# A change to a kernel

A Trainium2 kernel in Tile. Each change is traced through the code before it is run; then its result is given, and at the end why.

## The inputs

From the reference program:

~~~python
D_MODEL = 1024
BATCH = 1
SEQ = 256
DEPTH = 2
GRID_W = 64
CTX_LEN = 256
N_HEADS = 8
N_KV_HEADS = 2
HEAD_DIM = 128
Q_PER_KV = N_HEADS // N_KV_HEADS
ROPE_THETA = 10000.0
Q_BLOCK = 128
GLA_HEADS = 4
GLA_DK = D_MODEL // 2 // GLA_HEADS
GLA_DV = D_MODEL // GLA_HEADS
GLA_RANK = 16
GLA_TAU = 16.0
GLA_CHUNK = 64
CONV_CH = D_MODEL
CONV_WIDTH = 31
D_FF = -(-8 * D_MODEL // (3 * 256)) * 256
ALPHA = (2.0 * DEPTH) ** 0.25
BETA = (8.0 * DEPTH) ** -0.25
NORM_EPS = 1e-6
ATT_Q = N_HEADS * HEAD_DIM
ATT_KV = N_KV_HEADS * HEAD_DIM
GLA_K = GLA_HEADS * GLA_DK
GLA_V = GLA_HEADS * GLA_DV
N_BRANCH = 3
MEM_SPLITS = (ATT_KV, ATT_KV, GLA_K, GLA_V, 2 * GLA_RANK)
REST_SPLITS = (ATT_Q, GLA_K, GLA_V, 2 * CONV_CH, N_BRANCH * D_MODEL)
MEM_COLS = sum(MEM_SPLITS)
IN_COLS = MEM_COLS + sum(REST_SPLITS)
kernel_name = 'hybrid_gla_conformer_gqa_diffusion_trunk'
_drawn_inputs = setup_inputs
def setup_inputs(seed: int = 0) -> dict:
    key = jax.random.key(seed)
    ks = jax.random.split(key, 27)
    def nrm(i, shape, scale):
        return jax.random.normal(ks[i], shape, jnp.float32) * scale
    D = D_MODEL
    L = DEPTH
    return {
        'x': nrm(0, (BATCH, SEQ, D), 1.0),
        'c': nrm(1, (BATCH, D), 1.0),
        'ctx': nrm(2, (BATCH, CTX_LEN, D), 1.0),
        'c_ctx': nrm(3, (D,), 1.0),
        'w_ada': nrm(4, (L, D, 6 * D), 0.3 * D ** -0.5),
        'b_ada': nrm(5, (L, 6 * D), 0.02),
        'w_in': nrm(6, (L, D, IN_COLS), D ** -0.5),
        'q_norm': 1.0 + nrm(7, (L, HEAD_DIM), 0.02),
        'k_norm': 1.0 + nrm(8, (L, HEAD_DIM), 0.02),
        'w_att_o': nrm(9, (L, ATT_Q, D), ATT_Q ** -0.5),
        'gla_w_a2': nrm(10, (L, 2, GLA_RANK, GLA_K), GLA_RANK ** -0.5),
        'gla_b_a': nrm(11, (L, 2, GLA_K), 0.5),
        'gla_norm': 1.0 + nrm(12, (L, GLA_DV), 0.02),
        'w_gla_o': nrm(13, (L, GLA_V, D), GLA_V ** -0.5),
        'conv_w_dw': nrm(14, (L, CONV_WIDTH, 1, CONV_CH), CONV_WIDTH ** -0.5),
        'conv_b_dw': nrm(15, (L, CONV_CH), 0.02),
        'conv_ln_g': 1.0 + nrm(16, (L, CONV_CH), 0.02),
        'conv_ln_b': nrm(17, (L, CONV_CH), 0.02),
        'w_conv_o': nrm(18, (L, CONV_CH, D), CONV_CH ** -0.5),
        'w_out': nrm(19, (L, D, D), BETA * D ** -0.5),
        'ln1_g': 1.0 + nrm(20, (L, D), 0.02),
        'ln1_b': nrm(21, (L, D), 0.02),
        'w_ff_gate': nrm(22, (L, D, D_FF), D ** -0.5),
        'w_ff_up': nrm(23, (L, D, D_FF), D ** -0.5),
        'w_ff_down': nrm(24, (L, D_FF, D), BETA * D_FF ** -0.5),
        'ln2_g': 1.0 + nrm(25, (L, D), 0.02),
        'ln2_b': nrm(26, (L, D), 0.02),
    }
def setup_inputs(seed=0):
    import zlib
    import numpy as np
    out = dict(_drawn_inputs(seed))
    spreads = {}
    factors = {'ctx': 8.0,
     'c_ctx': 8.0,
     'b_ada': 6.691,
     'q_norm': 8.0,
     'k_norm': 8.0,
     'w_att_o': 7.242,
     'gla_w_a2': 8.0,
     'gla_b_a': 8.0,
     'gla_norm': 28.108,
     'conv_b_dw': 8.0,
     'conv_ln_g': 29.324,
     'conv_ln_b': 28.357}
    for name, (base, spread) in spreads.items():
        noise = np.random.default_rng([zlib.crc32(name.encode()), seed]).standard_normal(out[name].shape)
        drawn = base * np.exp(spread * noise) if base else spread * noise
        out[name] = jnp.asarray(drawn.astype(out[name].dtype))
    for name, factor in factors.items():
        out[name] = (out[name] * factor).astype(out[name].dtype)
    return out
~~~

## The kernel

This version passes the check below. Parts that the changes do not touch are left out, as marked.

~~~python
import math
import numpy as np
import concourse.bacc as bacc
import concourse.bass as bass
import concourse.tile as tile
from concourse import mybir
from concourse.bass_utils import run_bass_kernel_spmd
from concourse.masks import make_identity
F32 = mybir.dt.float32
F32R = mybir.dt.float32r
U8 = mybir.dt.uint8
BF16 = mybir.dt.bfloat16
AF = mybir.ActivationFunctionType
ALU = mybir.AluOpType
AX = mybir.AxisListType
DEPTH = 2
D = 1024
KC = 8
NH = 8
HD = 128
GH = 4
CW = 31
DFF = 2816
FC = DFF // 128
ALPHA = (2.0 * DEPTH) ** 0.25
EPS = 1e-6
QSCALE = 128 ** -0.5
CONV_LAG = (2500, 2500)
NX_GLU, NX_FF = 2, 3
LEVELS = (1, 2, 4, 8, 16, 32, 64)
OFF = {1: 0, 2: 256, 4: 384, 8: 448, 16: 480, 32: 496, 64: 504, 128: 508}
NSUM = 510
FM_KG, FM_QG, FM_R, FM_GA, FM_GG, FM_GATE = 0, 4, 8, 16, 24, 32
C_TAP, C_CB, C_CG, C_CBETA, C_BA, C_GN, C_QN, C_KN, NCOL = 0, 248, 256, 264, 272, 280, 282, 283, 284
def cap(t, off, dims):
    a = t[:]
    return bass.AP(tensor=a.tensor, offset=a.offset + off, ap=[list(a.ap[0])] + [list(d) for d in dims])
def win(y, sel, off):
    return cap(y, sel.start * 271 + off, [[271, sel.stop - sel.start], [1, 256]])
class Trunk:
    BUFS = dict(hl=32, y=8, qt=8, kv=2, g=6, raw=3, whi=3, wlo=2, t4=4, tA=3, tB=5, pt=2, S=4, h1=4, sm=32, st=6,
                mc=3, half=1, cacc=1, jk=1)
    def __init__(self, nc, tc, I, O, pool, psum, cpool):
        self.nc, self.tc, self.I, self.O = nc, tc, I, O
        self.pool, self.psum, self.cpool = pool, psum, cpool
        self.n = 0
        self.fenced = self.lastmm = None
        self.bg = []
    def nm(self, s):
        self.n += 1
        return f"{s}_{self.n}"
    def T(self, tag, shape, dt=F32, name=None):
        return self.pool.tile(shape, dt, tag=tag, bufs=self.BUFS[tag], name=self.nm(name or tag))
    def PS(self, tag, shape=(128, 512)):
        return self.psum.tile(list(shape), F32, tag=tag, bufs=dict(mm=4, tr=2, sd=2)[tag], name=self.nm(tag))
    def step(self, n=1):
        for _ in range(n):
            for g in self.bg[:2]:
                try:
                    next(g)
                except StopIteration:
                    self.bg.remove(g)
    def rstd(self, out, in_, mul, add, n):
        nc = self.nc
        t = self.T("sm", [128, 4])
        if mul is None:
            nc.gpsimd.tensor_scalar(out=t[:, :n], in0=in_, scalar1=add, scalar2=None, op0=ALU.add)
        else:
            nc.gpsimd.tensor_scalar(out=t[:, :n], in0=in_, scalar1=mul, scalar2=add, op0=ALU.mult, op1=ALU.add)
        nc.gpsimd.tensor_tensor(out=out, in0=t[:, :n], in1=self.mhalf.to_broadcast([128, n]), op=ALU.pow)
    def split(self, hi, lo, src, eng=None):
        nc = self.nc
        nc.scalar.activation(out=hi, in_=src, func=AF.Copy)
        (eng or nc.vector).tensor_tensor(out=lo, in0=src, in1=hi.bitcast(F32), op=ALU.subtract)
    def wload(self, src, n=1024):
        nc, tc = self.nc, self.tc
        with tc.high_priority(offset=3000):
            raw = self.T("raw", [128, 1024])
            nc.sync.dma_start(out=raw[:, :n], in_=src)
            hi = self.T("whi", [128, 1024], F32R)
            lo = self.T("wlo", [128, 1024], F32R)
            self.split(hi[:, :n], lo[:, :n], raw[:, :n])
        return hi, lo
    def mm(self, *a, **k):
        i = self.nc.tensor.matmul(*a, **k)
        if self.fenced is not None:
            self.tc.add_manual_dep(i.ins, self.fenced, mybir.DependencyInfo(
                mybir.DependencyClass.NoSync, mybir.DependencyReason.DATA), reason="order")
            self.fenced = None
        self.lastmm = i.ins.name
    def fence(self):
        self.fenced = self.lastmm
    def mm3(self, ps, w, xs, first, last):
        (wh, wl), (xh, xl) = w, xs
        mm = self.mm
        mm(ps, wh, xh, start=first, stop=False)
        mm(ps, wh, xl, start=False, stop=False)
        mm(ps, wl, xh, start=False, stop=last)
    def fm(self, src, ps, mov, m=128):
        hi, lo = self.wload(src, KC * m)
        for k in range(KC):
            s = slice(k * m, (k + 1) * m)
            self.mm3(ps, (hi[:, s], lo[:, s]), mov[k], k == 0, k == KC - 1)
    def tm(self, srcs, stat, tiles, ncol=512, pss=None):
        pss = [self.PS("mm") for _ in tiles]
        nk = 2 * len(srcs)
        for j, src in enumerate(srcs):
            hi, lo = self.wload(src, 2 * ncol)
            for i, t in enumerate(tiles):
                for kk in range(2):
                    k = 2 * j + kk
                    s = slice(kk * ncol, (kk + 1) * ncol)
                    xh, xl = stat(t, k)
                    mm = self.mm
                    o = pss[i][:, :ncol]
                    mm(o, xh, hi[:, s], start=(k == 0), stop=False)
                    mm(o, xh, lo[:, s], start=False, stop=False)
                    mm(o, xl, hi[:, s], start=False, stop=(k == nk - 1))
            self.step()
        return pss
    def consts(self):
        nc, I, cp = self.nc, self.I, self.cpool
        def C(name, shape, dt=F32):
            return cp.tile(shape, dt, name=name)
# ... lines 125 to 137 left out
    def load_consts(self):
        nc, I = self.nc, self.I
        mf = self.T("t4", [128, len(LEVELS), 128], name="mf")
        nc.sync.dma_start(out=mf, in_=I["masks"])
        nc.vector.tensor_copy(self.masks, mf)
    def layer_consts(self, l):
        nc, I = self.nc, self.I
        cols = self.cpool.tile([128, NCOL], F32, tag="cols", bufs=1, name=self.nm("cols"))
# ... lines 146 to 150 left out
        nc.sync.dma_start(out=qk, in_=I["qknorm"][l].unsqueeze(0).to_broadcast([128, 2, 128]))
        cs = self.T("tB", [128, 2, 2, 128], name="cs")
        nc.sync.dma_start(out=cs, in_=I["cossin"])
        self.rope = [self.T("tA", [128, 2, 2, 128], name="rope") for _ in range(2)]
# ... lines 155 to 158 left out
    def silu_c(self):
        nc = self.nc
        c = self.T("tB", [128, KC, 32])
        nc.sync.dma_start(out=c, in_=self.I["cc"])
        t = self.T("tB", [128, KC, 32])
        nc.scalar.activation(out=t, in_=c, func=AF.Tanh, scale=0.5)
        nc.vector.tensor_scalar(out=t, in0=t, scalar1=0.5, scalar2=0.5, op0=ALU.mult, op1=ALU.add)
        nc.vector.tensor_tensor(out=self.sc, in0=t, in1=c, op=ALU.mult)
    def ada_gen(self, l, r, res):
        nc, I = self.nc, self.I
        ps = self.PS("mm")
        for k in range(KC):
            for hf in range(2):
# ... lines 172 to 174 left out
                for g in range(2):
                    gg = 2 * hf + g
                    nc.tensor.matmul(ps[32 * gg:32 * gg + 32, :], self.sc[:, k, :], raw[:, g * 512:(g + 1) * 512],
                                     start=(k == 0), stop=(k == KC - 1))
            yield
        b = self.T("tB", [128, 512])
        nc.sync.dma_start(out=b, in_=I["b_ada"][l, r])
        m = self.T("tB", [128, 512])
        nc.vector.tensor_tensor(out=m, in0=ps, in1=b, op=ALU.add)
        tr = self.PS("tr", (128, 4, 128))
# ... lines 185 to 205 left out
        yield
    def stats(self, st):
        nc = self.nc
        mv = self.T("sm", [128, 2])
        nc.vector.bn_aggr(out=mv, in_=st)
        rs = self.T("sm", [128, 1])
        self.rstd(rs, mv[:, 1:2], None, EPS, 1)
        return mv, rs
    def modulate(self, xn, s, shc, scc, h, col):
        nc = self.nc
        for k2 in range(0, KC, 2):
# ... lines 217 to 221 left out
            for kk in range(2):
# ... lines 223 to 225 left out
                nc.scalar.activation(out=hi[:, a], in_=tr[:, kk, :], func=AF.Identity,
                                     scale=scc[:, k:k + 1], bias=shc[:, k:k + 1])
                t = self.T("h1", [128, 256], name="mt")
                nc.vector.tensor_scalar(out=t, in0=tr[:, kk, :], scalar1=scc[:, k:k + 1], scalar2=shc[:, k:k + 1],
                                        op0=ALU.mult, op1=ALU.add)
                nc.vector.tensor_tensor(out=lo[:, a], in0=t, in1=hi[:, a].bitcast(F32), op=ALU.subtract)
    def k_proc(self, t, ps, rope):
        nc = self.nc
        ss = self.T("sm", [128, 2])
        for v in range(2):
            jk = self.T("jk", [128, 128], BF16)
            nc.scalar.activation(out=jk, in_=ps[:, v * 128:(v + 1) * 128], func=AF.Square,
                                 accum_out=ss[:, v:v + 1])
        rk = self.T("sm", [128, 2])
        self.rstd(rk, ss, 1.0 / HD, EPS, 2)
        nc.scalar.activation(out=self.v[:, t, :], in_=ps[:, 256:512], func=AF.Copy)
        kn = self.T("h1", [128, 2, 128], name="kn")
        nc.vector.tensor_tensor(out=kn, in0=ps[:, :256].rearrange("p (v d) -> p v d", v=2),
                                in1=rk.unsqueeze(2).to_broadcast([128, 2, 128]), op=ALU.mult)
        if rope:
            kr = self.T("h1", [128, 2, 128], name="kr")
            self.roped(kn, kr, self.rope[1][:, t], 2, nc.gpsimd)
            kn = kr
        tr = self.PS("tr", (128, 2, 128))
        for v in range(2):
            nc.tensor.transpose(tr[:, v, :], kn[:, v, :], self.ident)
        nc.scalar.activation(out=self.kT[:, :, t * 128:(t + 1) * 128], in_=tr, func=AF.Copy,
                             scale=1.0 if rope else self.col[:, C_KN:C_KN + 1])
    def roped(self, x, c, tab, n, eng):
        eng.tensor_tensor(out=c, in0=x, in1=tab[:, 0:1, :].to_broadcast([128, n, 128]), op=ALU.mult)
        eng.tensor_tensor(out=x, in0=x, in1=tab[:, 1:2, :].to_broadcast([128, n, 128]), op=ALU.mult)
        sw = x.rearrange("p n (i two) -> p n i two", two=2)
        cw = c.rearrange("p n (i two) -> p n i two", two=2)
        eng.tensor_tensor(out=cw, in0=cw, in1=sw[:, :, :, ::-1], op=ALU.add)
    def q_proc(self, t, n, ps, rope):
        nc = self.nc
        ss = self.T("sm", [128, 4])
        for h in range(4):
            jk = self.T("jk", [128, 128], BF16)
            nc.scalar.activation(out=jk, in_=ps[:, h * 128:(h + 1) * 128], func=AF.Square,
                                 accum_out=ss[:, h:h + 1])
        sc = self.cpool.tile([128, 4], F32, tag="qsc", bufs=16, name=self.nm("qsc"))
        self.rstd(sc, ss, None, HD * EPS, 4)
        pv = ps.rearrange("p (h d) -> p h d", h=4)
        qr = self.T("tB", [128, 4, 128], name="qr")
        if rope:
            self.roped(pv, qr, self.rope[0][:, t], 4, nc.vector)
        else:
            nc.scalar.activation(out=qr, in_=pv, func=AF.Copy)
        tr = self.PS("tr", (128, 4, 128))
        for h in range(4):
            nc.tensor.transpose(tr[:, h, :], qr[:, h, :], self.ident)
        qT = self.T("qt", [128, 4, 128], name="qT")
        nc.scalar.activation(out=qT, in_=tr, func=AF.Copy, scale=1.0 if rope else self.col[:, C_QN:C_QN + 1])
        self.qT[(t, n)] = (qT, sc)
    def attend(self, st, n, oa, ntok):
        nc = self.nc
        ko = 0 if st == 0 else 256
        nk = 512 - ko
        nkc = nk // 128
        for hh in range(4):
            h = 4 * n + hh
            for tt in range(2):
                t = 2 * st + tt
                qT, sc = self.qT[(t, n)]
                ps = self.PS("sd")
                nc.tensor.matmul(ps[:, :nk], qT[:, hh, :], self.kT[:, n, ko:512], start=True, stop=True)
                mx = self.T("sm", [128, 1])
                nc.vector.tensor_reduce(out=mx, in_=ps[:, :nk], op=ALU.max, axis=AX.X)
                nb = self.T("sm", [128, 1])
                nc.vector.scalar_tensor_tensor(out=nb, in0=mx, scalar=-1.0, in1=sc[:, hh:hh + 1],
                                               op0=ALU.mult, op1=ALU.mult)
                P = self.T("tA", [128, 512], name="P")
                sm = self.T("sm", [128, 1])
                nc.scalar.activation(out=P[:, :nk], in_=ps[:, :nk], func=AF.Exp, scale=sc[:, hh:hh + 1], bias=nb,
                                     accum_out=sm)
                ri = self.T("sm", [128, 1])
                nc.vector.reciprocal(out=ri, in_=sm)
                nc.vector.tensor_scalar(out=P[:, :nk], in0=P[:, :nk], scalar1=ri, scalar2=None, op0=ALU.mult)
                tr = self.PS("tr", (128, 4, 128))
                for c in range(nkc):
                    nc.tensor.transpose(tr[:, c, :], P[:, c * 128:(c + 1) * 128], self.ident)
                pt = self.T("pt", [128, 4, 128], name="pt")
                nc.scalar.activation(out=pt[:, :nkc], in_=tr[:, :nkc, :], func=AF.Copy)
                po = self.PS("sd", (128, 128))
                for c in range(nkc):
                    nc.tensor.matmul(po, self.v[:, ko // 128 + c, n * 128:(n + 1) * 128],
                                     pt[:, c, :], start=(c == 0), stop=(c == nkc - 1))
                cpg = 512 // ntok
                hi, lo = oa[h // cpg]
                a = (h % cpg) * 256 + t * 128
                self.split(hi[:, a:a + 128], lo[:, a:a + 128], po)
            yield
    def gla_prep(self, h):
        nc = self.nc
        ea = self.T("t4", [128, 2, 512], name="ea")
        sums = [self.T("t4", [128, 2, NSUM], name="sums") for _ in range(2)]
        w2 = self.T("h1", [128, 2, 128], name="w2")
        nc.sync.dma_start(out=w2[:32], in_=self.I["w2"][self.l, h])
        for d in range(2):
            ps = self.PS("sd")
            nc.tensor.matmul(ps, w2[:32, d, :], self.glrT, start=True, stop=True)
            b = self.col[:, C_BA + d * 4 + h:C_BA + d * 4 + h + 1]
            nc.scalar.activation(out=ea[:, d, :], in_=ps, func=AF.Abs, bias=b)
            for s in range(2):
                nc.vector.tensor_scalar(out=sums[s][:, d, 0:256], in0=ps[:, s * 256:(s + 1) * 256], scalar1=b,
                                        scalar2=0.0, op0=ALU.add, op1=ALU.min)
        nc.scalar.activation(out=ea, in_=ea, func=AF.Exp, scale=-1.0)
        nc.scalar.activation(out=ea, in_=ea, func=AF.Ln, bias=1.0)
        for s in (1, 0):
            g = sums[s][:, :, 0:256]
            nc.vector.tensor_tensor(out=g, in0=g, in1=ea[:, :, s * 256:(s + 1) * 256], op=ALU.subtract)
            for lev in LEVELS:
                a, n = OFF[lev], 256 // lev
                nc.vector.tensor_tensor(out=sums[s][:, :, a + n:a + n + n // 2], in0=sums[s][:, :, a:a + n:2],
                                        in1=sums[s][:, :, a + 1:a + n:2], op=ALU.add)
            nc.scalar.activation(out=sums[s], in_=sums[s], func=AF.Exp, scale=1.0 / 16)
        return sums
    def gla_head(self, h, kq, vg, og, last):
        nc = self.nc
        W = 256
        E = self.gla_prep(h)
        yield
        X, at = {}, {}
        order = (1, 0)
        for s in order:
            X[s] = self.T("t4", [128, 4, W], name="X")
            nc.scalar.activation(out=cap(X[s], W, [[2 * W, 2], [1, W]]),
                                 in_=kq[s][:, 0:1, :].to_broadcast([128, 2, W]), func=AF.Copy)
            if last and s == 1:
                continue
            nc.vector.tensor_tensor(out=cap(X[s], 2 * W, [[-2 * W, 2], [1, W]]), in0=E[s][:, :, 0:W],
                                    in1=kq[s][:, 1:2, :].to_broadcast([128, 2, W]), op=ALU.mult)
            at[s] = self.T("h1", [128, 2, 128], name="at")
            ps = self.PS("sd", (128, 2, 128))
            for c in range(2):
                a = slice(c * 128, (c + 1) * 128)
                nc.tensor.matmul(ps[:, c, :], kq[s][:, 0, a], kq[s][:, 1, a], start=True, stop=True)
            nc.vector.tensor_tensor(out=at[s], in0=ps, in1=self.diag2.unsqueeze(1).to_broadcast([128, 2, 128]),
                                    op=ALU.mult)
        yield
        for i, lev in enumerate(LEVELS):
            nb = W // (2 * lev)
            for s in order:
                full = not (last and s == 1)
                if full:
                    ps = self.PS("sd", (128, 2, 128))
                    dims = [[2 * W + lev, 2], [1, lev]]
                    if 64 // lev > 1:
                        dims = [[2 * lev, 64 // lev]] + dims
                    if lev == 1:
                        kk = kq[s][:, 0, :]
                    else:
                        kk = self.T("h1", [128, W], name="kk")
# ... lines 380 to 401 left out
            if i % 2:
                yield
        S = {}
        for s in order:
            need = [(0, 0), (1, 1)] if s == 0 else [(0, 0), (0, 1), (1, 1), (1, 0)]
            tr = self.PS("tr", (128, 4, 128))
            for i, (d, c) in enumerate(need):
                nc.tensor.transpose(tr[:, i, :], X[s][:, 1 + 2 * d, c * 128:(c + 1) * 128], self.ident)
            kt = self.T("tB", [128, 4, 128], name="kt")
            nc.scalar.activation(out=kt[:, :len(need)], in_=tr[:, :len(need)], func=AF.Copy)
            before = {}
            if s == 0:
                before[(0, 0)], before[(1, 1)] = S[0], S[1]
            for r in range(len(need) // 2):
                up = self.PS("sd", (128, 2, 256))
                for d in range(2):
                    i = r if d == 0 else len(need) // 2 + r
                    c = need[i][1]
                    nc.tensor.matmul(up[:, d, :], kt[:, i, :], vg[s][:, c, :], start=True, stop=True)
                    new = self.T("S", [128, 256], name="S")
                    old = before.get((d, c))
                    if old is None:
                        nc.scalar.activation(out=new, in_=up[:, d, :], func=AF.Copy)
                    else:
# ... lines 426 to 431 left out
                    else:
                        S[d] = new
            yield
            if last and s == 1:
                continue
            tr = self.PS("tr", (128, 2, 2, 128))
            for c in range(2):
                a = slice(c * 128, (c + 1) * 128)
                ps = self.PS("sd")
                ops = [(at[s][:, c, :], vg[s][:, c, :])]
                for d in range(2):
                    if before.get((d, c)) is not None:
                        ops.append((X[s][:, 2 - 2 * d, a], before[(d, c)]))
                for i, (l, r) in enumerate(ops):
                    nc.tensor.matmul(ps[:, :256], l, r, start=(i == 0), stop=(i == len(ops) - 1))
                on = self.T("h1", [128, 256], name="on")
# ... lines 448 to 450 left out
                self.rstd(rs, ss, 1.0 / 256, EPS, 1)
                nc.scalar.activation(out=on, in_=ps[:, :256], func=AF.Copy, scale=rs)
                for e in range(2):
                    nc.tensor.transpose(tr[:, e, c, :], on[:, e * 128:(e + 1) * 128], self.ident)
            for e in range(2):
                o = og[2 * h + e] if not last else og[h]
                a = slice(s * W, (s + 1) * W) if not last else slice(e * W, (e + 1) * W)
                nc.scalar.activation(out=o[:, a], in_=tr[:, e].rearrange("p c t -> p (c t)"), func=AF.Copy,
                                     scale=self.hcol[:, C_GN + e:C_GN + e + 1])
            yield
    def conv_gen(self, ys, grp, ntok, hl):
        nc = self.nc
        cpg = 512 // ntok
        y = ys[grp]
        for ci in range(cpg):
            k = grp * cpg + ci
            tap = lambda t: self.hcol[:, C_TAP + k * CW + t:C_TAP + k * CW + t + 1]
            cb = self.col[:, C_CB + k:C_CB + k + 1]
            sel = slice(0, 2) if cpg == 1 else slice(ci, ci + 1)
            n = 2 if cpg == 1 else 1
            acc = self.T("cacc", [128, n, 256], name="acc")
            nc.vector.tensor_scalar(out=acc, in0=win(y, sel, 0), scalar1=tap(0), scalar2=cb,
                                    op0=ALU.mult, op1=ALU.add)
            order = [t for t in range(1, CW) if t != 15] + [15]
            for i, t in enumerate(order):
                out = win(y, sel, 15) if t == 15 else acc
                nc.vector.scalar_tensor_tensor(out=out, in0=win(y, sel, t), scalar=tap(t), in1=acc,
                                               op0=ALU.mult, op1=ALU.add)
                if i % 8 == 7:
                    yield
            yv = win(y, sel, 15)
            if k == 0:
                nc.gpsimd.tensor_copy(self.csum_v(ntok), yv)
            else:
                nc.gpsimd.tensor_tensor(out=self.csum_v(ntok), in0=self.csum_v(ntok), in1=yv, op=ALU.add)
            yield
    def csum_v(self, ntok):
        return self.csum.rearrange("p (s t) -> p s t", t=256)[:, :ntok // 256, :]
    def conv_fin(self, ys, ntok, hl):
        nc = self.nc
        cpg = 512 // ntok
        ng = KC // cpg
# ... lines 493 to 545 left out
    def post_load(self, t, xsrc):
        u = [self.T("hl", [128, 512], name="u") for _ in range(2)]
        for n in range(2):
            self.nc.sync.dma_start(out=u[n], in_=xsrc[t][:, n * 512:(n + 1) * 512])
        return u, self.T("st", [128, 2, 6])
    def post_a(self, us, n, ps, fs, gate):
        nc = self.nc
        u, st = us
        t1 = self.T("tB", [128, 512], name="pt1")
        nc.vector.scalar_tensor_tensor(out=t1, in0=ps, scalar=fs, in1=gate[:, n * 512:(n + 1) * 512], op0=ALU.mult, op1=ALU.mult)
        nc.vector.scalar_tensor_tensor(out=u[n], in0=u[n], scalar=ALPHA, in1=t1, op0=ALU.mult, op1=ALU.add)
        nc.vector.bn_stats(out=st[:, n, :], in_=u[n])
    def post_b(self, t, us, ln, xdst, nxt):
        nc = self.nc
        u, st = us
        mv, rs = self.stats(st)
        st = self.T("st", [128, 2, 6])
        for n in range(2):
            a = slice(n * 512, (n + 1) * 512)
            nc.vector.tensor_scalar(out=u[n], in0=u[n], scalar1=mv[:, 0:1], scalar2=rs,
                                    op0=ALU.subtract, op1=ALU.mult)
            nc.vector.tensor_tensor(out=u[n], in0=u[n], in1=ln[0][:, a], op=ALU.mult)
            nc.vector.tensor_tensor(out=u[n], in0=u[n], in1=ln[1][:, a], op=ALU.add)
            nc.sync.dma_start(out=xdst[t][:, a], in_=u[n])
            if nxt is not None:
                nc.vector.bn_stats(out=st[:, n, :], in_=u[n])
        if nxt is None:
            return
        mv, rs = self.stats(st)
        xn = [self.T("tB", [128, 512], name="xn") for _ in range(2)]
        for n in range(2):
            nc.vector.tensor_scalar(out=xn[n], in0=u[n], scalar1=mv[:, 0:1], scalar2=rs,
                                    op0=ALU.subtract, op1=ALU.mult)
        nxt[t] = xn
    def out_phase(self, srcs, stat, tiles, fs, l, lni, xsrc, xdst, nxt):
        nc, I = self.nc, self.I
        ln = []
        for i in range(2):
            b = self.T("t4", [128, 1024], name="lnb")
            nc.sync.dma_start(out=b, in_=I["lnrows"][l, 2 * lni + i].unsqueeze(0).to_broadcast([128, 1024]))
            ln.append(b)
        for st in range(len(tiles) // 2):
            ts = tiles[2 * st:2 * st + 2]
            gate = self.T("t4", [128, 1024], name="gate")
            nc.sync.dma_start(out=gate, in_=self.grow[2 * l + lni][st:st + 1, :].to_broadcast([128, 1024]))
            us = {t: self.post_load(t, xsrc) for t in ts}
            for n in range(2):
                pss = self.tm(srcs[n], stat, ts)
                for i, t in enumerate(ts):
                    self.post_a(us[t], n, pss[i], fs, gate)
                    if n == 1:
                        self.post_b(t, us[t], ln, xdst, nxt)
    def run(self):
        nc, tc, I, O = self.nc, self.tc, self.I, self.O
        self.consts()
        xn = {}
        for t in range(4):
            x = [self.T("hl", [128, 512], name="x0") for _ in range(2)]
            st = self.T("st", [128, 2, 6])
            for n in range(2):
                nc.sync.dma_start(out=x[n], in_=I["x"][t][:, n * 512:(n + 1) * 512])
                nc.vector.bn_stats(out=st[:, n, :], in_=x[n])
            mv, rs = self.stats(st)
            for n in range(2):
                nc.vector.tensor_scalar(out=x[n], in0=x[n], scalar1=mv[:, 0:1], scalar2=rs, op0=ALU.subtract,
                                        op1=ALU.mult)
            xn[t] = x
# ... lines 613 to 617 left out
        for _ in self.ada_gen(0, 0, mod):
# ... lines 619 to 625 left out
    def layer(self, l, xn, mod, x0, x1, x2, mgd):
        nc, tc, I = self.nc, self.tc, self.I
        last = l == DEPTH - 1
        tiles = [0, 1] if last else [0, 1, 2, 3]
        ntok = 128 * len(tiles)
        cpg = 512 // ntok
        ng = KC // cpg
        self.l = l
        self.layer_consts(l)
        ada = []
        def step(n=1):
            if ada:
                try:
                    next(ada[0])
                except StopIteration:
                    ada.pop(0)
            self.step(n)
        def movs(units):
            return [(units[k // cpg][0][:, (k % cpg) * ntok:(k % cpg + 1) * ntok],
                     units[k // cpg][1][:, (k % cpg) * ntok:(k % cpg + 1) * ntok])
                    for k in range(len(units) * cpg)]
        def group(src, g, mov, sl=None):
            ps = self.PS("mm")
            for ci in range(cpg):
                if sl is None:
                    self.fm(src(g * cpg + ci), ps[:, ci * ntok:(ci + 1) * ntok], mov)
                else:
                    self.fm(src(g * cpg + ci), ps[:, sl], [(a[:, sl], b[:, sl]) for a, b in mov])
                step()
            return ps
        def staged(first, total, prep, body):
            if last:
                prep(0)
                for g in range(total):
                    body(g, slice(0, 512), None)
                return
            for st in range(2):
                prep(st)
                for g in range(first):
                    sl = slice(st * 256, st * 256 + 256)
                    body(g, sl, sl)
            for g in range(first, total):
                body(g, slice(0, 512), None)
        def pair(tag="hl"):
            return self.T(tag, [128, 512], F32R, name="hi"), self.T(tag, [128, 512], F32R, name="lo")
        wfm = lambda base: (lambda c: I["wfm"][l, base + c])
        h = [pair() for _ in range(KC)]
        mc = mod.pop((l, 0))
        def prep1(s):
            self.modulate([xn.pop(2 * s), xn.pop(2 * s + 1)], s, mc[:, s * 16:s * 16 + 8],
                          mc[:, s * 16 + 8:s * 16 + 16], lambda k: h[k], lambda k: s * 256)
        hx = [(a[:, :ntok], b[:, :ntok]) for a, b in h]
        stat = lambda t, k: (h[k][0][:, t * 128:(t + 1) * 128], h[k][1][:, t * 128:(t + 1) * 128])
        ys = []
        hl_cv = []
        self.csum = self.cpool.tile([128, 512], F32, tag="csum", bufs=1, name=self.nm("csum"))
        def glu(g, sl, only):
            pg = group(wfm(FM_GG), g, hx, only)
            ss = slice(sl.start // 256, sl.stop // 256)
            v = lambda t: t.rearrange("p (s t) -> p s t", t=256)[:, ss, :]
            th = self.T("tA", [128, 512], name="gth")
            nc.scalar.activation(out=th[:, sl], in_=pg[:, sl], func=AF.Tanh, scale=0.5)
            pa = group(wfm(FM_GA), g, hx, only)
            if len(ys) <= g:
                y = self.T("y", [128, 557], name="y")
                nc.gpsimd.memset(cap(y, 0, [[271, 3], [1, 15]]), 0.0)
                ys.append(y)
            nc.vector.scalar_tensor_tensor(out=win(ys[g], ss, 15), in0=v(th), scalar=1.0, in1=v(pa),
                                           op0=ALU.add, op1=ALU.mult)
            if sl.stop == 512:
                with tc.high_priority(offset=-CONV_LAG[l]):
                    for _ in self.conv_gen(ys, g, ntok, hl_cv):
                        pass
        staged(NX_GLU, ng, prep1, glu)
        if last:
            prep1(1)
        self.kT = self.T("kv", [128, 2, 512], name="kT")
        self.v = self.T("kv", [128, 4, 256], name="v")
        pss = self.tm([I["wkv"][l, j] for j in range(4)], stat, [0, 1, 2, 3])
        for t in range(4):
            self.k_proc(t, pss[t], t < 2)
        pg = self.PS("mm")
        self.fm(I["wglr"][l], pg[:32, :], h, m=32)
        self.glrT = self.cpool.tile([32, 512], F32, tag="glrT", bufs=1, name=self.nm("glrT"))
        nc.scalar.activation(out=self.glrT, in_=pg[:32, :], func=AF.Copy)
        og = [self.T("qt", [128, 512], name="og") for _ in range(ng)]
        heads = []
        def gla_in(hd):
            self.fence()
            kq = [self.T("g", [128, 2, 256], name="kq") for s in range(2)]
            vg = [self.T("g", [128, 2, 256], name="vg") for s in range(2)]
            ps = self.PS("mm")
            self.fm(I["wfm"][l, FM_KG + hd], ps, h)
            for s in range(2):
                nc.scalar.activation(out=kq[s][:, 0, :], in_=ps[:, s * 256:(s + 1) * 256], func=AF.Copy)
            step()
            ps = self.PS("mm")
            self.fm(I["wfm"][l, FM_QG + hd], ps[:, :ntok], hx)
            for s in range(ntok // 256):
                nc.scalar.activation(out=kq[s][:, 1, :], in_=ps[:, s * 256:(s + 1) * 256], func=AF.Copy, scale=QSCALE)
            step()
            pss = [self.PS("mm") for _ in range(4)]
            mm = self.mm
            for j in range(2):
                hi, lo = self.wload(I["wvg"][l, hd, j])
                for t in range(4):
                    o = pss[t][:, :256]
                    for kk in range(4):
                        k = 4 * j + kk
                        s = slice(kk * 256, (kk + 1) * 256)
                        xh, xl = stat(t, k)
                        mm(o, xh, hi[:, s], start=(k == 0), stop=False)
                        mm(o, xh, lo[:, s], start=False, stop=False)
                        mm(o, xl, hi[:, s], start=False, stop=(k == KC - 1))
                step()
            for t in range(4):
                nc.scalar.activation(out=vg[t // 2][:, t % 2, :], in_=pss[t][:, :256], func=AF.Copy)
            g = self.gla_head(hd, kq, vg, og, last)
            self.bg.append(g)
            heads.append(g)
        attn = []
        gla_in(0)
        self.qT = {}
        oa = [pair() for _ in range(ng)]
        for n in range(2):
            pss = self.tm([I["wq"][l, n, j] for j in range(4)], stat, tiles)
            for i, t in enumerate(tiles):
                self.q_proc(t, n, pss[i], t < 2)
            for st in range(ntok // 256):
                a = self.attend(st, n, oa, ntok)
                self.bg.append(a)
                attn.append(a)
        def branch(i, src, wy, gates, mid=None):
            mov = movs(src)
            out = []
            for g in range(ng):
                if mid and g == ng // 2:
                    mid()
                if gates is None:
                    pg = group(wfm(FM_GATE + 8 * (0, 2, 1)[i]), g, hx)
                    th = self.T("tA", [128, 512], name="tg")
                    nc.scalar.activation(out=th, in_=pg, func=AF.Tanh, scale=0.5)
                else:
                    th = gates[g]
                if i:
                    old = self.T("pt", [128, 512], name="mgold")
                    nc.sync.dma_start(out=old, in_=mgd[i - 1][g])
                py = group(lambda c: I["wbr"][l, wy, c], g, mov)
                p = self.T("tB", [128, 512], name="mgp")
                nc.vector.scalar_tensor_tensor(out=p, in0=th, scalar=1.0, in1=py, op0=ALU.add, op1=ALU.mult)
                if i:
                    nc.gpsimd.tensor_tensor(out=p, in0=p, in1=old, op=ALU.add)
                if i < 2:
                    nc.sync.dma_start(out=mgd[i][g], in_=p)
                else:
                    hi, lo = pair()
                    self.split(hi, lo, p)
                    out.append((hi, lo))
            return out
        def finish(gens):
            while any(g in self.bg for g in gens):
                self.step()
        gla_in(1)
        finish(attn)
        ada.append(self.ada_gen(l, 1, mod))
        fin = self.conv_fin(ys, ntok, hl_cv)
        self.bg.append(fin)
        def mid():
            finish(heads[:1])
            gla_in(2)
        branch(0, oa, 0, None, mid)
        finish(heads[:2])
        gla_in(3)
        ada.append(self.ada_gen(l, 2, mod))
        finish([fin])
        branch(1, hl_cv, 2, None)
        sg = []
        for g in range(ng):
            pg = group(wfm(FM_GATE + 8), g, hx)
            th = self.T("y", [128, 557], name="sg")
            tv = cap(th, 0, [[1, 512]])
            nc.scalar.activation(out=tv, in_=pg, func=AF.Tanh, scale=0.5)
            sg.append(tv)
        finish(heads)
        while ada:
            step()
        ogs = []
        for g in range(ng):
            pr = group(wfm(FM_R), g, hx)
            th = self.T("tA", [128, 512], name="rth")
            nc.scalar.activation(out=th, in_=pr, func=AF.Tanh, scale=0.5)
            nc.vector.scalar_tensor_tensor(out=th, in0=th, scalar=1.0, in1=pr, op0=ALU.add, op1=ALU.mult)
            nc.vector.tensor_tensor(out=th, in0=th, in1=og[g], op=ALU.mult)
            hi, lo = pair()
            self.split(hi, lo, th)
            ogs.append((hi, lo))
        mg = branch(2, ogs, 1, sg)
        def tok(units):
            def f(t, k):
                o = (k % cpg) * ntok + t * 128
                return units[k // cpg][0][:, o:o + 128], units[k // cpg][1][:, o:o + 128]
            return f
        mc, mc2 = mod.pop((l, 1)), mod.pop((l, 2))
        xm = {}
        self.out_phase([[I["wout"][l, n, j] for j in range(4)] for n in range(2)], tok(mg), tiles, 0.5, l, 0,
                       x0, x1, xm)
        h2 = [pair() for _ in range(ng)]
        def prep2(s):
            self.modulate([xm.pop(2 * s), xm.pop(2 * s + 1)], s, mc[:, s * 16 + 8:s * 16 + 16],
                          mc2[:, s * 16:s * 16 + 8], lambda k: h2[k // cpg],
                          lambda k: (k % cpg) * ntok + s * 256)
        mov = movs(h2)
        if not last:
            ada.append(self.ada_gen(l + 1, 0, mod))
        act = []
        def ffn(g, sl, only):
            pg = group(lambda c: I["wff"][l, 0, c], g, mov, only)
            th = self.T("tA", [128, 512], name="fth")
            nc.scalar.activation(out=th[:, sl], in_=pg[:, sl], func=AF.Tanh, scale=0.5)
            nc.vector.scalar_tensor_tensor(out=th[:, sl], in0=th[:, sl], scalar=1.0, in1=pg[:, sl], op0=ALU.add,
                                           op1=ALU.mult)
            pu = group(lambda c: I["wff"][l, 1, c], g, mov, only)
            nc.vector.tensor_tensor(out=th[:, sl], in0=th[:, sl], in1=pu[:, sl], op=ALU.mult)
            if len(act) <= g:
                if g < 8:
                    act.append(pair("hl"))
                elif g < 12:
                    act.append(tuple(cap(self.T("y", [128, 557], F32R), 0, [[1, 512]]) for _ in range(2)))
                elif g < 16:
                    act.append(pair("qt"))
                elif g < 18:
                    x = self.T("kv", [128, 2, 512], F32R)
                    act.append((x[:, 0, :], x[:, 1, :]))
                elif g < 21:
                    act.append(pair("g"))
                else:
                    x = self.T("t4", [128, 2, 512], F32R)
                    act.append((x[:, 0, :], x[:, 1, :]))
            hi, lo = act[g]
# ... lines 865 to 870 left out
def rope_tables():
    t = np.arange(256)
    row = (t // 64).astype(np.float32)
    col = (t % 64).astype(np.float32)
    inv = (np.float32(10000.0) ** (-np.arange(0, 64, 2, dtype=np.float32) / np.float32(64))).astype(np.float32)
    ang = np.concatenate([row[:, None] * inv, col[:, None] * inv], axis=-1).astype(np.float32)
    c, s = np.cos(ang).astype(np.float32), np.sin(ang).astype(np.float32)
    ce = np.repeat(c, 2, axis=1)
    se = np.stack([s, -s], axis=-1).reshape(256, 128)
    cs = np.stack([ce, se], axis=1).reshape(2, 128, 2, 128)
    return np.ascontiguousarray(cs.transpose(1, 0, 2, 3))
def level_masks():
    j = np.arange(128)[:, None]
    i = np.arange(128)[None, :]
    m = [((j // (2 * s) == i // (2 * s)) & (j // s != i // s)) for s in LEVELS]
    return np.ascontiguousarray(np.stack(m, axis=1).astype(np.float32))
def pack(x, c, ctx, c_ctx, w_ada, b_ada, w_in, q_norm, k_norm, w_att_o, gla_w_a2, gla_b_a, gla_norm, w_gla_o,
         conv_w_dw, conv_b_dw, conv_ln_g, conv_ln_b, w_conv_o, w_out, ln1_g, ln1_b, w_ff_gate, w_ff_up, w_ff_down,
         ln2_g, ln2_b):
    L = DEPTH
    f = lambda a: np.ascontiguousarray(a)
    def fmaj(w, m=128):
        l, k, n = w.shape
        return f(w.reshape(l, k // 128, 128, n // m, m).transpose(0, 3, 2, 1, 4).reshape(l, n // m, 128, k // 128 * m))
    def tmaj(w, n=512):
        l, k, nn = w.shape
        kk = 1024 // n
        return f(w.reshape(l, k // (128 * kk), kk, 128, nn // n, n).transpose(0, 4, 1, 3, 2, 5)
                 .reshape(l, nn // n, k // (128 * kk), 128, 1024))
    col = lambda a, n: a.reshape(L, n, 128).transpose(0, 2, 1)
    taps = conv_w_dw.reshape(L, CW, 8, 128).transpose(0, 3, 2, 1).reshape(L, 128, 8 * CW)
    cols = np.concatenate([
        taps, col(conv_b_dw, 8), col(conv_ln_g, 8), col(conv_ln_b, 8),
        gla_b_a.reshape(L, 2, 4, 128).transpose(0, 3, 1, 2).reshape(L, 128, 8),
        col(gla_norm, 2), q_norm.reshape(L, 128, 1), k_norm.reshape(L, 128, 1)], axis=2)
# ... lines 906 to 924 left out
def kernel(**inputs):
    arrays = pack(**{k: np.asarray(v) for k, v in inputs.items()})
    nc = bacc.Bacc("TRN2", target_bir_lowering=False, num_devices=1)
    I = {k: nc.dram_tensor("in_" + k, a.shape, mybir.dt.from_np(a.dtype), kind="ExternalInput").ap()
         for k, a in arrays.items()}
    O = {"out": nc.dram_tensor("out_x", (2, 128, D), F32, kind="ExternalOutput").ap()}
    with tile.TileContext(nc) as tc:
        with tc.tile_pool(name="cp", bufs=1) as cpool, tc.tile_pool(name="sb", bufs=1) as pool, \
                tc.tile_pool(name="ps", bufs=1, space=bass.MemoryType.PSUM) as psum:
            Trunk(nc, tc, I, O, pool, psum, cpool).run()
    r = run_bass_kernel_spmd(nc, [{"in_" + k: a for k, a in arrays.items()}], core_ids=[0])
    return r.results[0]["out_x"].reshape(1, 256, D)
~~~

## The check

Each version is built for the chip and then run in the instruction-level simulator with its race detector on. The run must end, and the outputs must be finite and agree with the reference within bounds. A version can fail by a data race, a semaphore race, a deadlock, NaN or inf, wrong values, a read of memory that it has not written, or a refusal by the build. The simulator fills memory that was never written with NaN and refuses most reads of bytes that still belong to an earlier tile. Tile gives a tile its slot at its first write; tiles of one tag take their slots in the order in which the code first writes them, while other ready work may be reordered; a deadlock over slots is found when the kernel is built.

## Change 1, to the kernel above

~~~diff
--- before.py
+++ after.py
@@ -653,10 +653,12 @@
                     self.fm(src(g * cpg + ci), ps[:, sl], [(a[:, sl], b[:, sl]) for a, b in mov])
                 step()
             return ps
-        def staged(first, total, prep, body):
+        def staged(first, total, prep, body, mid=None):
             if last:
                 prep(0)
                 for g in range(total):
+                    if g == first and mid:
+                        mid()
                     body(g, slice(0, 512), None)
                 return
             for st in range(2):
@@ -664,6 +666,8 @@
                 for g in range(first):
                     sl = slice(st * 256, st * 256 + 256)
                     body(g, sl, sl)
+            if mid:
+                mid()
             for g in range(first, total):
                 body(g, slice(0, 512), None)
         def pair(tag="hl"):
@@ -696,14 +700,26 @@
                 with tc.high_priority(offset=-CONV_LAG[l]):
                     for _ in self.conv_gen(ys, g, ntok, hl_cv):
                         pass
-        staged(NX_GLU, ng, prep1, glu)
-        if last:
-            prep1(1)
-        self.kT = self.T("kv", [128, 2, 512], name="kT")
-        self.v = self.T("kv", [128, 4, 256], name="v")
-        pss = self.tm([I["wkv"][l, j] for j in range(4)], stat, [0, 1, 2, 3])
-        for t in range(4):
-            self.k_proc(t, pss[t], t < 2)
+        attn = []
+        def qkv():
+            if last:
+                prep1(1)
+            self.kT = self.T("kv", [128, 2, 512], name="kT")
+            self.v = self.T("kv", [128, 4, 256], name="v")
+            pss = self.tm([I["wkv"][l, j] for j in range(4)], stat, [0, 1, 2, 3])
+            for t in range(4):
+                self.k_proc(t, pss[t], t < 2)
+            for n in range(2):
+                pss = self.tm([I["wq"][l, n, j] for j in range(4)], stat, tiles)
+                for i, t in enumerate(tiles):
+                    self.q_proc(t, n, pss[i], t < 2)
+                for st in range(ntok // 256):
+                    a = self.attend(st, n, oa, ntok)
+                    self.bg.append(a)
+                    attn.append(a)
+        self.qT = {}
+        oa = [pair() for _ in range(ng)]
+        staged(NX_GLU, ng, prep1, glu, qkv)
         pg = self.PS("mm")
         self.fm(I["wglr"][l], pg[:32, :], h, m=32)
         self.glrT = self.cpool.tile([32, 512], F32, tag="glrT", bufs=1, name=self.nm("glrT"))
@@ -743,18 +759,7 @@
             g = self.gla_head(hd, kq, vg, og, last)
             self.bg.append(g)
             heads.append(g)
-        attn = []
         gla_in(0)
-        self.qT = {}
-        oa = [pair() for _ in range(ng)]
-        for n in range(2):
-            pss = self.tm([I["wq"][l, n, j] for j in range(4)], stat, tiles)
-            for i, t in enumerate(tiles):
-                self.q_proc(t, n, pss[i], t < 2)
-            for st in range(ntok // 256):
-                a = self.attend(st, n, oa, ntok)
-                self.bg.append(a)
-                attn.append(a)
         def branch(i, src, wy, gates, mid=None):
             mov = movs(src)
             out = []
~~~

### Trace

1. The hunks in order.
   - `staged` gains `mid`, called before body `first` (last layer) or after the two stages (layer 0).
   - The block building kT and v (tag kv) moves into `qkv`, together with the wq projections (mm banks, qt, qsc, tB) and the creation of the attends. In the last layer `prep1(1)` moves there too.
   - `self.qT` and `oa` (tag hl) are created before `staged`.
   - The old q block after `gla_in(0)` is removed, with its eight `self.step()` calls from `tm`. So `gla_in(0)` and `gla_in(1)` now follow each other, with only function definitions between.

2. Names. `qkv` reads `oa`, `attn`, `stat`, `tiles` and `self.qT`; all are bound before `staged(NX_GLU, ng, prep1, glu, qkv)`. The mid parameter of `branch` is separate. Closed.

3. Is h complete when `qkv` reads it? In layer 0 both `prep(st)` calls come first. In the last layer `prep1(1)` opens `qkv`. wkv uses tiles 0..3, and all are written by then. Closed.

4. Tag hl in layer 0, 32 slots: x0 takes 8 and h takes 16. oa takes 16, first written in `attend`, after `prep1(1)` has read the last x0. 16 + 16 = 32 once x0 is released. hl_cv still comes after oa. Closed.

5. Tag tA, 3 slots: the two rope tiles stay until the last roped `q_proc`, all inside `qkv`. During the second wq `tm`, P rotates through the one free slot. Afterwards th of `glu` and P share three slots. A th waiting for `pa` leaves two for P. Closed.

6. Tag qt, 8 slots: layer 0 writes 8 qT inside `qkv`; og comes later from `gla_head`, so qT must be released by the attends alone. Count the steps, with `for g in self.bg[:2]`.
   - After n=0, bg = [a00, a10]. The second `tm` gives 4 steps, so both yield 4 times. Then a01 and a11 are appended.
   - Bodies g=2..7 call `group` twice each with cpg=1: 12 steps. Step 1 ends a00 and a10, steps 2-5 advance a01 and a11, and step 6 ends them.
   So every attend is traced before `gla_in(0)`. Closed.

7. mm banks: `qkv` runs between bodies, when no pg or pa is pending, so four mm tiles for `tm` can rotate. Closed.

8. The removed steps. Previously `gla_in(0)` appended head 0, and the two `tm` calls gave it 8 steps before `gla_in(1)`. In layer 0 a head yields 1 (prep) + 1 (X) + 3 (levels i = 1, 3, 5) + 4 (two per s) = 9 times. The four steps inside `gla_in(1)` then finished it before head 1 was appended. Two heads were never traced interleaved there.
   After the change bg is empty when `gla_in(0)` appends g0. `gla_in(1)` steps after kg, after qg and after each of two j: 4 steps. So g0 has done prep, X, levels 0-1 and levels 2-3. Then g1 is appended. `finish(attn)` returns at once; conv_fin is appended third: bg = [g0, g1, fin].

9. `branch(0, oa, ...)` now steps both heads before `mid()` calls `finish(heads[:1])`. First step: g0 traces levels 4 and 5. Then g1 traces `gla_prep(1)`. Second step: g0 traces level 6 and the s=1 state stage. Is that order safe for the slots?

10. Tag t4, 4 slots. Head 0 wrote ea, sums, sums, then X[1] in the fourth slot and X[0] in the slot that ea released. So at the first branch step t4 holds sums0[0], sums0[1], X0[1], X0[0]. Head 1 needs three new ones: `ea` and two `sums`.

11. When can head 0 release them? X0[s] is read by `nc.tensor.transpose(tr[:, i, :], X[s][:, 1 + 2 * d, ...], self.ident)` and by `ops.append((X[s][:, 2 - 2 * d, a], before[(d, c)]))`. Both uses lie in the state stage, traced in or after the second step. The readers of sums0 lie partly in lines left out, so assume the most favourable case, that both are free after level 5. Then at most two t4 slots are free while X0[0] and X0[1] live.

12. Tag sd, 2 PSUM slots. `gla_prep(1)` writes, for d=0 and d=1, `ps = self.PS("sd")` and a matmul into it. Each ps is read by three instructions: `nc.scalar.activation(out=ea[:, d, :], ...)` and `tensor_scalar(out=sums[s][:, d, 0:256], ...)` for s=0 and s=1. The outputs are three t4 tiles. With at most two slots free, the `sums[1]` write for d=0 cannot start, so ps of d=0 is not released; d=1 is stuck likewise. Both sd slots stay held.

13. Can head 0 go on without sd? Level 6 in the second step does `ps = self.PS("sd", (128, 2, 128))`, and the state stage does `up = self.PS("sd", (128, 2, 256))`. Both are first written after the two ps of `gla_prep(1)` in code order, and tiles of one tag take slots in that order. So head 0 waits for sd, sd waits for a third t4 slot, and that slot waits for X0[0] or X0[1].
   Is X0[1] perhaps finished by the s=1 transposes alone? No: layer 0 is not last, so its output `ps` (also sd) is followed by matmuls that read X0[1]. X0[0] is transposed only after the s=1 stage, and its own output matmuls also use sd. Neither can be released. The cycle closes.

14. Could reordering of ready work break it? Nothing in the cycle is ready: the `sums[1]` writes lack a slot, and head 0's next sd writes come later in their tag. The generator order is fixed Python order, so the cycle does not depend on timing.

15. Remaining places. Tag g has 6 slots and the two heads want 8; vg of head 1 waits for head 0's tiles while the four mm banks are held. Head 0's printed tail does not use mm, so this alone would only wait, but it cannot end now. The fence names an earlier matmul, so it adds no back edge. Operands and shapes of the moved instructions are unchanged.

16. Weighing: names, h, hl, tA, qt and mm close. What remains is a slot cycle in layer 0 between t4 and sd, caused by interleaving heads 0 and 1 once the q block and its steps left the gap. It rests on printed lines, occurs on every schedule, and would be found while the kernel is built, before any value is computed. The forecast is a deadlock.

Verdict before the run: it deadlocks (chance of passing: 4 in 100).

### Result

The version deadlocked.

~~~text
DeadlockException: Deadlock detected!
Tile cols_2111_10167 (needed by I-10168, InstDMACopy from kernel.py::146) is waiting for a slot of tag 'cols' of pool 'cp' (bufs=1); all of that tag's slots are held by cols_49_240.
Tile ea_764_3315 (needed by I-3322, InstActivation from kernel.py::329) is waiting for a slot of tag 't4' of pool 'sb' (bufs=4); all of that tag's slots are held by X_719_3051, X_722_3059, sums_710_2984, sums_711_2985.
Tile sd_777_3391 (needed by I-3394, InstMatmult from kernel.py::384) is waiting for a slot of tag 'sd' of pool 'ps' (bufs=2); all of that tag's slots are held by sd_768_3320, sd_769_3325.
Tile mm_885_3814 (needed by I-3821, InstMatmult from kernel.py::85) is waiting for a slot of tag 'mm' of pool 'ps' (bufs=4); all of that tag's slots are held by mm_753_3274, mm_771_3352, mm_820_3545, mm_866_3735.
Tile wlo_926_3957 (needed by I-3959, InstTensorTensor from kernel.py::74) is waiting for a slot of tag 'wlo' of pool 'sb' (bufs=2); all of that tag's slots are held by wlo_888_3818, wlo_909_3895.
Tile raw_956_4136 (needed by I-4137, InstDMACopy from kernel.py::79) is waiting for a slot of tag 'raw' of pool 'sb' (bufs=3); all of that tag's slots are held by raw_924_3954, raw_944_4038, raw_952_4078.
Tile whi_945_4040 (needed by I-4042, InstActivation from kernel.py::73) is waiting for a slot of tag 'whi' of pool 'sb' (bufs=3); all of that tag's slots are held by whi_887_3817, whi_908_3894, whi_925_3956.
If the tiles on a line above must be live at the same time, raise bufs= for their tag or give some of them another tag.
  line 936, in kernel: with tile.TileContext(nc) as tc:
~~~

## Trying a fix

Steps 8 to 13 found this fault. Here ea_764 already lacks a t4 slot beside X_719, X_722, sums_710 and sums_711; sd_768 and sd_769 are the two ps of head 1's gla_prep, and sd_777 likely belongs to head 0's levels. Head 0 must end first.

~~~diff
--- before.py
+++ after.py
@@ -791,6 +791,8 @@
             while any(g in self.bg for g in gens):
                 self.step()
+        finish(heads)
         gla_in(1)
         finish(attn)
+        self.step(4)
         ada.append(self.ada_gen(l, 1, mod))
         fin = self.conv_fin(ys, ntok, hl_cv)
~~~

Head 0 is written out wholly before head 1 takes a t4 or sd tile, so that cycle is gone. The four steps give head 1 the lead of 4 yields it had in layer 0; with 8 steps in branch 0 it ends before gla_in(2). conv_fin keeps its step count. The risk left is an unseen line in conv_fin or the tail, or a slot cycle around the moved attends; their printed counts close. Chance of passing: 85 in 100.

The patched version passed the check.

The run confirms that tracing head 0 whole before `gla_in(1)` removes the cycle; the patched version was not run on a chip. The patch cures the fault. It gives up interleaving head 0 with the second head's projections; no run tested `self.step(4)` alone. "Head 0 must end first" is too strong: another tag for some `t4` tiles is a possible way. The matmul that needs `sd_777` is at `kernel.py::384`, among the left-out lines 380 to 401 of the level loop. Head 1 has traced only its `gla_prep` by then, so the tile belongs to head 0, at level 6. In `mid`, `finish(heads[:1])` leaves head 1's end to step counts; `finish(heads[:2])` would state it.

## Why change 1 failed

The deciding rule comes from the check's statement that tiles of one tag are first written in code order. The two `ps` of head 1's `gla_prep` come before head 0's level 6 tile and take both `sd` slots. They stay held because their readers write `ea_764` and the `sums`, which need `t4` slots that head 0 gives up only after it has had `sd` slots again.

Before the change, the q block's eight steps, plus those in `gla_in(1)`, finished head 0 before head 1 was appended. The `cols`, `mm`, `wlo`, `raw` and `whi` lines are likely followers.

On a chip. The build stops while the instructions are being ordered, so no program exists and nothing reaches a chip.

The trace in hindsight. The forecast was right. Steps 8 to 13 decided it, with the true cause, and the patched version bears it out.

Step 11 rested on left-out lines and assumed both `sums` free; the message shows them held, so the first blocked tile is `ea_764`, not the `sums[1]` that steps 12 and 14 name, and step 13's "third t4 slot" was the first.

Step 15 is false in "it cannot end now" for tag `g`: the printed reads of head 0's kq end with `lev == 1`, traced inside `gla_in(1)`, and the message lists no `g` tile waiting. Its "the four mm banks are held" by head 1's values fails too: of the holders, `mm_771`, `mm_820` and `mm_866` are created after `ea_764`. The counts of steps 6, 8 and 9 recount correctly. Step 5 is false, without harm, for one rope tile: `self.rope[1]` is read last in `k_proc`, and only `self.rope[0]` stays until the last roped `q_proc`, so P has two free `tA` slots during the second wq `tm`, not one.

To carry over. When a block that advances background generators is moved, recount the steps between one generator's append and the next one's. If two instances can now interleave, add up their live tiles per tag, and look for a tile of one tag that is held until a slot of another is free.
